# Attention layer with two gated branches, prompt pass and cached decode step

A Trainium2 kernel in Tile, and a series of changes to it. Each change is traced through the code, then its result is given.

`tile_order` lists 82 weight tiles; for each after the first three, which `mm` runs, `slot` runs 24 split-precision matmuls (high and low halves of weight and activation) on each of three 344-column chunks, in three parts. `part_end` closes a part: it calls `run_early`, which `slot` also calls before `evac`, then runs one attention phase (`lane_s`, `lane_t` or `lane_pv`), then the functions that `after` queued in `later`, then one step each of the `dec` and `mer` generators, and advances `now`. TensorE does the matmuls and transposes, ScalarE and VectorE evacuate PSUM and do the softmax work, GpSimd does subtractions and products, and the sync queue moves data. `tc.manual_schedule()` keeps each engine in code order, tags with fixed `bufs` share slots, and dependencies between engines follow the order in which the code writes and reads each tile. Branch outputs go through `o_dr` to `ev_z`, and the tail multiplies by the gates, projects and adds the residual.

## The inputs

The reference program's inputs, by name, type and shape:

~~~text
x_prompt: float32 [1, 1024, 1024]
x_sample: float32 [8, 1, 1024]
cache_a1_kv: float32 [1, 8, 128, 2, 8, 64]
cache_a2_kv: float32 [1, 8, 512, 2, 8, 64]
cache_a3_kv: float32 [1, 8, 2048, 2, 8, 64]
cache_b_kv: float32 [1, 8, 128, 2, 2, 64]
norm_gain: float32 [1, 1024]
w_in: float32 [1, 1024, 8448]
qk_norm_a: float32 [1, 3, 2, 64]
qk_norm_b: float32 [1, 2, 64]
b_sinks: float32 [1, 8]
w_branch_a: float32 [1, 512, 1024]
w_branch_b: float32 [1, 512, 1024]
w_out: float32 [1, 1024, 1024]
~~~

## The kernel

This version passes the check below.

~~~python
from contextlib import ExitStack
import numpy as np
import concourse.bass as bass
import concourse.tile as tile
from concourse import mybir
from concourse._compat import with_exitstack
from concourse.masks import make_identity
F32 = mybir.dt.float32
F32R = mybir.dt.float32r
BF16 = mybir.dt.bfloat16
AF = mybir.ActivationFunctionType
ALU = mybir.AluOpType
AX = mybir.AxisListType
PSUM = bass.MemoryType.PSUM
DRAM = bass.MemoryType.DRAM
D = 1024
T = 1024
NB = 8
TT = T + NB
KK = D // 128
CH = 344
NCH = 3
WIN = (128, 512, 2048)
DIL = (1, 4, 16)
KEEP = (128, 512, 1024)
EPS = 1e-6
NEG = -1e30
NT_IN = 66
NT_ALL = 82
def tile_order():
    g = [(k, 0, d) for d in range(8) for k in ("ga", "gb")]
    def gates(n):
        return [g.pop(0) for _ in range(n)]
    o = gates(3) + [("k", 3, 0), ("v", 3, 0), ("q", 3, 0)]
    for c in range(1, 4):
        o += gates(2) + [("q", 3, c)]
    o += gates(2)
    for c in range(4):
        for x in range(3):
            o += [("q", x, c), ("k", x, c), ("v", x, c)] + gates(1 if x == 1 else 0)
    o += gates(len(g))
    o += [("zb", 0, c) for c in range(4)]
    o += [("za", 0, c) for c in range(4)]
    o += [("br", 0, d) for d in range(8)]
    o += [("out", 0, d) for d in range(8)]
    return o
ORDER = tile_order()
def heads(g, c):
    return (2 * c, 2 * c + 1) if g < 3 else (c, 4 + c)
@with_exitstack
def hybrid_step(ctx: ExitStack, tc: tile.TileContext, a):
    nc = tc.nc
    ctx.enter_context(tc.manual_schedule())
    def pool(name, **kw):
        return ctx.enter_context(tc.tile_pool(name=name, bufs=1, **kw))
    cst = pool("cst")
    wp = pool("wp")
    hp = pool("hp")
    ps = pool("ps", space=PSUM)
    dr = pool("dr", space=DRAM)
    def psum(tag, bufs, dt=F32, name=None):
        return ps.tile([128, 512], dt, tag=tag, bufs=bufs, name=name or "ps_" + tag)
    ident = cst.tile([128, 128], F32, name="ident")
    make_identity(nc, ident)
    blk = cst.tile([128, 128], F32R, name="blk")
    gain = cst.tile([128, KK], F32, name="gain")
    qkg = cst.tile([128, 8], F32, name="qkg")
    eps = cst.tile([128, 1], F32, name="eps")
    sel = cst.tile([128, 8], F32, name="sel")
    selT = cst.tile([8, 128], F32, name="selT")
    dbias = cst.tile([128, 8, 8], F32, name="dbias")
    nsink = cst.tile([128, 8], F32, name="nsink")
    nc.vector.memset(eps, EPS)
    nc.scalar.preload_act_table_set("natural_log_exp_and_others")
    hi = hp.tile([128, KK, TT], F32R, name="h_hi")
    lo = hp.tile([128, KK, TT], F32R, name="h_lo")
    o_dr = dr.tile([8, 128, TT], F32, name="o_dr")
    st_dr = dr.tile([4, 3, T, 4], F32, name="st_dr")
    g_dr = {(k, d): dr.tile([128, TT], F32, name=f"{k}{d}_dr") for k in ("ga", "gb") for d in range(8)}
    sc_dr = dr.tile([8, 3, 2, T], F32, name="sc_dr")
    W = {}
    stage = {}
    def w_load(n, s=None):
        if n < NT_ALL:
            if s is None:
                s = wp.tile([128, KK, 128], F32, tag="ws", bufs=1, name="w_st")
            nc.sync.dma_start(s, a["w"][n])
            stage[n] = s
    def w_conv(n, pair=None):
        if n < NT_ALL:
            s = stage.pop(n)
            if pair:
                wh, wl = pair
            else:
                wh = wp.tile([128, KK, 128], F32R, tag="wh", bufs=2, name="w_hi")
                wl = wp.tile([128, KK, 128], F32R, tag="wl", bufs=2, name="w_lo")
            nc.scalar.activation(wh, s, AF.Copy)
            nc.gpsimd.tensor_tensor(wl, s, wh.bitcast(F32), op=ALU.subtract)
            W[n] = (wh, wl)
    def cache_copies():
        for g in (2, 1, 0):
            L = WIN[g]
            src, dst = a[f"ca{g}"], a[f"sa{g}"]
            step = 256
            for b in range(NB):
                for r in range(1, L, step):
                    e = min(r + step, L)
                    nc.sync.dma_start(dst[b, r - 1:e - 1], src[b, r:e])
                    yield
        nc.sync.dma_start(a["sb"][:, 0:127], a["cb"][:, 1:128])
        yield
    copies = cache_copies()
    bp = pool("bp")
    def rt(name):
        return bp.tile([128, TT], F32R, tag="B", bufs=18, name=name)
    def ft(name):
        return bp.tile([128, TT], F32, tag="B", bufs=18, name=name)
    ap2 = tc.alloc_tile_pool(name="att", bufs=1, reuse_waits="tile")
    def tmp(tag, shape, dt=F32, bufs=1):
        return ap2.tile(shape, dt, tag=tag, bufs=bufs, name=tag)
    xs = [ft(f"x{k}") for k in range(KK)]
    sq = [ft(f"xsq{k}") for k in range(3)]
    def x_load(j):
        for k in range(KK):
            nc.sync.dma_start(xs[k][:, j * CH:(j + 1) * CH], a["xT"][:, k, j * CH:(j + 1) * CH])
    def h_parts(j):
        c = slice(j * CH, (j + 1) * CH)
        sv = [sq[k // 3][:, (k % 3) * CH:(k % 3 + 1) * CH] for k in range(KK)]
        rs = []
        def square(k):
            nc.scalar.activation(sv[k], xs[k][:, c], AF.Square)
        def add(k):
            if k > 1:
                nc.vector.tensor_tensor(sv[k % 2], sv[k % 2], sv[k], op=ALU.add)
            if k == KK - 1:
                nc.vector.tensor_tensor(sv[0], sv[0], sv[1], op=ALU.add)
        def root():
            pm = psum("w", 4)
            nc.tensor.matmul(pm[:, :CH], ones, sv[0], start=True, stop=True)
            r = tmp("rn", [128, CH], bufs=2)
            t = tmp("sq", [128, CH])
            rsqrt_act(r, t, pm[:, :CH], D)
            rsqrt_dve(r, t, pm[:, :CH], D)
            rs.append(r)
        def scale(k):
            x = xs[k][:, c]
            nc.vector.scalar_tensor_tensor(x, x, gain[:, k:k + 1], rs[0], op0=ALU.mult, op1=ALU.mult)
            nc.scalar.activation(hi[:, k, c], x, AF.Copy)
            nc.gpsimd.tensor_tensor(lo[:, k, c], x, hi[:, k, c].bitcast(F32), op=ALU.subtract)
        return square, root, scale, add
    def rsqrt_act(r, t, ssq, n):
        nc.scalar.activation(r, ssq, AF.Ln, scale=1.0 / n, bias=eps)
        nc.scalar.activation(r, r, AF.Exp, scale=-0.5)
        nc.scalar.activation(t, r, AF.Square)
    def rsqrt_dve(r, t, ssq, n):
        nc.vector.scalar_tensor_tensor(t, ssq, n * EPS, t, op0=ALU.add, op1=ALU.mult)
        nc.vector.scalar_tensor_tensor(r, t, -3.0 * n, r, op0=ALU.add, op1=ALU.mult)
    def dense_ops(pt, n, ch, ks, src):
        wh, wl = W[n]
        s_hi, s_lo = src
        c = slice(ch * CH, (ch + 1) * CH)
        ops = []
        for k, sk in ks:
            ops += [(wh[:, k], s_hi(sk)[:, c]), (wh[:, k], s_lo(sk)[:, c]), (wl[:, k], s_hi(sk)[:, c])]
        N = len(ops)
        def one(i):
            nc.tensor.matmul(pt[:, :CH], ops[i][0], ops[i][1], start=(i == 0), stop=(i == N - 1))
        return [lambda i=i: one(i) for i in range(N)]
    later, early = {}, {}
    now = [0]
    gens = {"dec": [], "mer": []}
    def after(parts, f, first=False):
        (early if first else later).setdefault(now[0] + parts, []).append(f)
    def spawn(lane, g, parts=1):
        after(parts, lambda: gens[lane].append([g, 0]))
    def step_gen(lane):
        if gens[lane]:
            e = gens[lane][0]
            if e[1] > 0:
                e[1] -= 1
                return
            try:
                e[1] = (next(e[0]) or 1) - 1
            except StopIteration:
                gens[lane].pop(0)
    def run_early():
        for f in early.pop(now[0], ()):
            f()
    def part_end(in_att):
        run_early()
        if in_att:
            att_part(now[0] % 3)
        while now[0] in later:
            for f in later.pop(now[0]):
                f()
        if in_att:
            step_gen("dec")
            step_gen("mer")
        now[0] += 1
    jobs = []
    class Job:
        pass
    def prep_q(j, h):
        if h == 0:
            j.sq = []
        t = rt("q_st")
        j.sq.append(t)
        s = slice(64 * h, 64 * h + 64)
        r = slice(64 - 64 * h, 128 - 64 * h)
        v = j.view(j.q[s, :T])
        nc.scalar.activation(j.view_o(t[s, :T]), v, AF.Copy)
        nc.gpsimd.tensor_tensor(j.view_o(t[r, :T]), v, j.view_o(t[s, :T]).bitcast(F32), op=ALU.subtract)
    def prep_k(j):
        j.kh = rt("k_hi")
        nc.scalar.activation(j.view_o(j.kh[:, :T]), j.view(j.k[:, :T]), AF.Copy)
    def prep_kl(j):
        j.sk = [rt("k_st0"), rt("k_st1")]
        for h in range(2):
            s = slice(64 * h, 64 * h + 64)
            r = slice(64 - 64 * h, 128 - 64 * h)
            nc.vector.tensor_tensor(j.view_o(j.sk[h][s, :T]), j.view(j.k[s, :T]), j.view_o(j.kh[s, :T]).bitcast(F32), op=ALU.subtract)
            nc.sync.dma_start(j.sk[h][r, :T].bitcast(F32), j.kh[s, :T].bitcast(F32))
    def prep_v(j, half):
        if half == 0:
            j.vv = []
        j.vv.append(rt("v"))
        pt = psum("w", 4)
        for i in range(4):
            nc.tensor.transpose(pt[:, 128 * i:128 * i + 128], j.keys(j.v, 4 * half + i), ident)
        def split():
            pv = pt.rearrange("p (x e) -> p x e", e=64)
            o = j.vv[half][:, :T].rearrange("p (x l e) -> p x l e", l=2, e=64)
            nc.scalar.activation(o[:, :, 0], pv, AF.Copy)
            nc.vector.tensor_tensor(o[:, :, 1], pv, o[:, :, 0].bitcast(F32), op=ALU.subtract)
        after(1, split)
    def unit_blocks(g, i):
        if g == 2:
            return [(4 * i + b, 4 * i + b, 1) for b in range(4)]
        out = []
        for b in (2 * i, 2 * i + 1):
            first = b == 0 if g in (0, 3) else b % 2 == 0
            out.append((b, b, 1) if first else (b, b - 1, 2))
        return out
    class Unit:
        pass
    def make_units(j):
        us = []
        for h in range(2):
            for i in range(2 if j.g == 2 else 4):
                u = Unit()
                u.j, u.h, u.i = j, h, i
                u.blocks = unit_blocks(j.g, i)
                u.n = 128 * sum(b[2] for b in u.blocks)
                u.last = h == 1 and i == (1 if j.g == 2 else 3)
                us.append(u)
        return us
    def stage_s(u):
        j, h = u.j, u.h
        hd = heads(j.g, j.c)[h]
        s = slice(64 * h, 64 * h + 64)
        pt = psum("w", 4)
        u.p = tmp("P", [128, 512], bufs=3)
        o = 0
        for qb, kb, nk in u.blocks:
            q = slice(128 * qb, 128 * qb + 128)
            k = slice(128 * kb, 128 * (kb + nk))
            nc.tensor.matmul(pt[:, o:o + 128 * nk], j.sq[h][s, q], j.kh[s, k], start=True, stop=False)
            nc.tensor.matmul(pt[:, o:o + 128 * nk], j.sq[h][:, q], j.sk[h][:, k], start=False, stop=True)
            o += 128 * nk
        o = 0
        st = j.st
        for qb, kb, nk in u.blocks:
            c = slice(o, o + 128 * nk)
            bias = tab3[:, hd] if j.g == 2 else tab[:, hd, 256 - 128 * nk:]
            init = nsink[:, hd:hd + 1] if j.g == 3 else 3e38
            nc.vector.tensor_tensor_reduce(out=u.p[:, c], in0=pt[:, c], in1=bias, scale=-0.125, scalar=init,
                                           op0=ALU.add, op1=ALU.min, accum_out=st[:, qb, h:h + 1])
            o += 128 * nk
        def exps():
            o = 0
            for qb, kb, nk in u.blocks:
                c = slice(o, o + 128 * nk)
                nc.scalar.activation(u.p[:, c], u.p[:, c], AF.Exp, scale=-1.0, bias=st[:, qb, h:h + 1],
                                     accum_out=st[:, qb, 2 + h:3 + h])
                o += 128 * nk
        after(1, exps)
    pts = []
    def stage_t(u):
        j = u.j
        pt = psum("w", 4)
        for o in range(0, u.n, 128):
            nc.tensor.transpose(pt[:, o:o + 128], u.p[:, o:o + 128], ident)
        if not pts:
            pts.extend([(rt("pt_hi"), rt("pt_lo")) for _ in range(2)])
        qb, kb, nk = u.blocks[0]
        f = 128 * qb if j.g == 2 else 256 * qb - 128 * (nk - 1)
        def split():
            o = 0
            while o < u.n:
                (ph, pl), p0 = pts[(f + o) // T % len(pts)], (f + o) % T
                m = min(u.n - o, T - p0)
                nc.scalar.activation(ph[:, p0:p0 + m], pt[:, o:o + m], AF.Copy)
                nc.vector.tensor_tensor(pl[:, p0:p0 + m], pt[:, o:o + m], ph[:, p0:p0 + m].bitcast(F32), op=ALU.subtract)
                o += m
        after(1, split, True)
    ob = {}
    def stage_pv(u):
        j, h, i, g = u.j, u.h, u.i, u.j.g
        acts = []
        if g == 2:
            for b in range(4 * i, 4 * i + 4):
                acts.append((b, b, 1, 128 * b))
            acts.append(("end", i))
        elif g == 1:
            acts = [(2 * i, 2 * i, 2, 512 * i), (2 * i + 1, 2 * i + 1, 1, 512 * i + 256)]
            if i % 2:
                acts.append(("end", i // 2))
        else:
            acts = {0: [(0, 0, 2, 0)],
                    1: [(1, 1, 2, 256), (2, 2, 2, 512)],
                    2: [(3, 3, 1, 768), ("end", 0), (3, 4, 1, 896), (4, 4, 2, 1024)],
                    3: [(5, 5, 2, 1280), (6, 6, 2, 1536), (7, 7, 1, 1792), ("end", 1)]}[i]
        for act in acts:
            if act[0] == "end":
                evac_o(u, act[1])
                continue
            kb, qb, nq, f = act
            half = qb // 4
            first = half not in ob
            if first:
                ob[half] = psum("o", 2)
            pt = ob[half]
            c = slice(128 * (qb % 4), 128 * (qb % 4 + nq))
            (ph, pl), p0 = pts[f // T % len(pts)], f % T
            v0 = 256 * (kb % 4) + 128 * h
            for n, src in enumerate((ph, pl)):
                nc.tensor.matmul(pt[:, c], j.vv[kb // 4][:, v0:v0 + 128], src[:, p0:p0 + 128 * nq],
                                 start=(first and n == 0), stop=True, skip_group_check=True)
    def evac_o(u, half):
        j, h = u.j, u.h
        pt = ob.pop(half)
        if j.n is None:
            j.n = ft("n_t")
        t = tmp("ot", [64, 512])
        nc.scalar.activation(t, pt[64:128, :], AF.Copy)
        nc.vector.tensor_tensor(j.n[64 * h:64 * h + 64, 512 * half:512 * half + 512], pt[0:64, :], t, op=ALU.add)
    queue = []
    lanes = [[], []]
    def lane_pv(x):
        q = lanes[x]
        if q and q[0].t is not None and now[0] - q[0].t >= 2:
            u = q.pop(0)
            stage_pv(u)
            if u.last:
                after(2, u.j.done)
    def lane_t(x):
        for u in lanes[x]:
            if u.t is None:
                if now[0] - u.s >= 4:
                    stage_t(u)
                    u.t = now[0]
                return
    def lane_s(x):
        if queue:
            u = queue.pop(0)
            stage_s(u)
            u.s, u.t = now[0], None
            lanes[x].append(u)
    def att_part(part):
        if part == 0:
            lane_s(0)
        elif part == 1:
            lane_t(0)
        else:
            lane_pv(0)
    def merge(c, js):
        G = len(js)
        isb = js[0].g == 3
        oc = 4 + c if isb else c
        ml = tmp("ml", [128, 3, 8, 4], bufs=1)
        ss = tmp("mss", [128, 3, 8, 2], bufs=1)
        sm = tmp("msm", [128, 2, 8, 2], bufs=1)
        yield 2
        for x, j in enumerate(js):
            if j.g in (1, 2):
                d = st_dr[c, j.g]
                if j.g == 1:
                    nc.sync.dma_start(d.rearrange("(f p r) s -> p r f s", f=2, r=4),
                                      j.st.rearrange("p (r f) s -> p r f s", f=2))
                else:
                    v = d.rearrange("(s b w) x -> w s b x", b=8, w=2)
                    for w in range(2):
                        nc.sync.dma_start(v[w], j.st[64 * w:64 * w + 64])
        if not isb:
            yield 3
            for x in (1, 2):
                nc.sync.dma_start(ml[:, x], st_dr[c, js[x].g].rearrange("(b p) s -> p b s", p=128))
            yield 3
        if isb:
            j = js[0]
            hd = heads(3, c)
            for h in range(2):
                nc.scalar.activation(sm[:, 0, :, h], j.st[:, :, h], AF.Exp, bias=psink[:, hd[h]:hd[h] + 1])
            nc.vector.tensor_tensor(sm[:, 1], sm[:, 0], j.st[:, :, 2:4], op=ALU.add)
            nc.vector.reciprocal(ss[:, 0], sm[:, 1])
        else:
            nc.vector.tensor_copy(ml[:, 0], js[0].st)
            nc.vector.tensor_tensor(sm[:, 0], ml[:, 0, :, 0:2], ml[:, 1, :, 0:2], op=ALU.min)
            nc.vector.tensor_tensor(sm[:, 0], sm[:, 0], ml[:, 2, :, 0:2], op=ALU.min)
            for x in range(3):
                nc.vector.tensor_tensor(ss[:, x], sm[:, 0], ml[:, x, :, 0:2], op=ALU.subtract)
            nc.scalar.activation(ss, ss, AF.Exp)
            yield
            nc.vector.tensor_tensor(ml[:, :, :, 0:2], ss, ml[:, :, :, 2:4], op=ALU.mult)
            nc.vector.tensor_tensor(sm[:, 0], ml[:, 0, :, 0:2], ml[:, 1, :, 0:2], op=ALU.add)
            nc.vector.tensor_tensor(sm[:, 0], sm[:, 0], ml[:, 2, :, 0:2], op=ALU.add)
            nc.vector.reciprocal(sm[:, 1], sm[:, 0])
            nc.vector.tensor_tensor(ss, ss, sm[:, 1].unsqueeze(1).to_broadcast([128, 3, 8, 2]), op=ALU.mult)
        sr = tmp("msr", [128, 3, 2, 8], bufs=1)
        nc.vector.tensor_copy(sr[:, :G], ss[:, :G].rearrange("p g b h -> p g h b"))
        yield 3
        pm = psum("w", 4)
        n = 16 * G
        nc.tensor.transpose(pm[:n, :128], sr[:, :G].rearrange("p g h b -> p (g h b)"), ident)
        row = tmp("mrow", [48, 128], bufs=1)
        nc.vector.tensor_copy(row[:n], pm[:n, :128])
        yield 2
        d = sc_dr[oc]
        nc.sync.dma_start(d.rearrange("g h (b p) -> (g h b) p", p=128)[:n], row[:n])
        yield 3
        scs = []
        def load(quarter):
            sc = tmp("sc", [128, 3, 256], bufs=2)
            c0 = 256 * quarter
            for h in range(2):
                nc.sync.dma_start(sc[64 * h:64 * h + 64, :G], d[:G, h, c0:c0 + 256].partition_broadcast(64))
            scs.append(sc)
        load(0)
        load(1)
        yield 2
        for quarter in range(4):
            sc = scs[quarter]
            c0 = 256 * quarter
            for x, j in enumerate(js):
                if j.g == 1:
                    nv = j.n[:, :T].rearrange("p (r i) -> p i r", r=4)[:, 64 * quarter:64 * quarter + 64]
                    sv = sc[:, x].rearrange("p (i r) -> p i r", r=4)
                elif j.g == 2:
                    nv = j.n[:, :T].rearrange("p (r s) -> p s r", r=16)[:, 16 * quarter:16 * quarter + 16]
                    sv = sc[:, x].rearrange("p (s r) -> p s r", r=16)
                else:
                    nv = j.n[:, c0:c0 + 256]
                    sv = sc[:, x]
                eng = nc.vector if x == 0 else nc.gpsimd
                eng.tensor_tensor(sv, nv, sv, op=ALU.mult)
            if G == 3:
                nc.gpsimd.tensor_tensor(sc[:, 1], sc[:, 1], sc[:, 2], op=ALU.add)
                yield 2
                nc.vector.tensor_tensor(sc[:, 0], sc[:, 0], sc[:, 1], op=ALU.add)
            yield
            nc.sync.dma_start(o_dr[oc, :, c0:c0 + 256], sc[:, 0])
            if quarter < 2:
                load(quarter + 2)
            yield 1
        merged.add((oc, "m"))
    def dec_rows(srcs, g, c, kv=()):
        pm = psum("w", 4)
        for i, s in enumerate(srcs):
            nc.tensor.transpose(pm[:8, 128 * i:128 * i + 128], s[:, T:TT], ident)
        rs = []
        for i in range(len(srcs)):
            r = tmp("rw", [8, 128], bufs=14)
            nc.vector.tensor_copy(r, pm[:8, 128 * i:128 * i + 128])
            rs.append(r)
        for n, i in enumerate(kv):
            if g < 3:
                d = a[f"sa{g}"][:, WIN[g] - 1, n, 2 * c:2 * c + 2]
            else:
                d = a["sb"][:, 127, n]
            after(2, lambda d=d, r=rs[i]: nc.sync.dma_start(d.rearrange("b h e -> b (h e)"), r))
        return rs
    def dec_piece(g, c, kv):
        p = tmp("dkv", [128, 8, 128], bufs=2)
        if g < 3:
            src = a[f"ca{g}"]
            ap = bass.AP(tensor=src.tensor, offset=src.offset + kv * 512 + c * 128,
                         ap=[[8 * DIL[g] * 1024, 128], [DIL[g] * 1024, 8], [1, 128]])
        else:
            src = a["cb"]
            ap = bass.AP(tensor=src.tensor, offset=src.offset + kv * 128, ap=[[8 * 256, 128], [256, 8], [1, 128]])
        nc.sync.dma_start(p, ap)
        return p
    def dec_score(dj, x, g, c, qrow, krow):
        if x == 0:
            dj.sco = tmp("sco", [128, 3, 2, 8], bufs=2)
            dj.sls = tmp("sls", [8, 3, 2], bufs=2)
        kp = dec_piece(g, c, 0)
        yield 2
        pm = psum("w", 4)
        nc.tensor.matmul(pm[:, :128], selT, qrow, start=True, stop=True)
        yield
        qb = tmp("qb", [128, 128])
        nc.scalar.activation(qb, pm[:, :128], AF.Copy)
        t = krow if g < 3 else tmp("dvs", [8, 128])
        nc.vector.tensor_tensor(t, qrow, krow, op=ALU.mult)
        nc.vector.tensor_reduce(dj.sls[:, x], t.rearrange("p (h e) -> p h e", h=2), axis=AX.X, op=ALU.add)
        yield
        nc.gpsimd.tensor_tensor(kp, kp, qb.unsqueeze(1).to_broadcast([128, 8, 128]), op=ALU.mult)
        yield 4
        nc.vector.tensor_reduce(dj.sco[:, x].rearrange("p h k -> p k h"), kp.rearrange("p k (h e) -> p k h e", h=2), axis=AX.X, op=ALU.add)
        if x == 0 and g == 3:
            yield
    def decode(dj, c, gs, vrow, oc):
        G = len(gs)
        hd = heads(gs[0], c)
        sco, sls = dj.sco, dj.sls
        vps = [dec_piece(g, c, 1) for g in gs[:2]]
        for h in range(2):
            db = dbias[:, hd[h]].unsqueeze(1).to_broadcast([128, G, 8])
            nc.vector.scalar_tensor_tensor(sco[:, :G, h], sco[:, :G, h], 0.125, db, op0=ALU.mult, op1=ALU.add)
        nc.vector.tensor_scalar(sls[:, :G], sls[:, :G], 0.125, None, op0=ALU.mult)
        mx = tmp("dmx", [128, 2])
        nc.vector.tensor_reduce(mx, sco[:, :G].rearrange("p g h k -> p h g k"), axis=AX.XY, op=ALU.max)
        yield 2
        pm = psum("w", 4)
        nc.tensor.transpose(pm[:2, :128], mx, ident)
        m2 = tmp("dm2", [2, 8])
        nc.vector.tensor_reduce(m2, pm[:2, :128].rearrange("p (b k) -> p b k", b=8), axis=AX.X, op=ALU.max)
        yield 2
        pm = psum("w", 4)
        nc.tensor.transpose(pm[:8, :2], m2, ident[:2, :2])
        m8 = tmp("dm8", [8, 2])
        nc.vector.tensor_copy(m8, pm[:8, :2])
        for x in range(G):
            nc.vector.tensor_tensor(m8, m8, sls[:, x], op=ALU.max)
        if gs[0] == 3:
            for h in range(2):
                nc.vector.tensor_tensor(m8[:, h:h + 1], m8[:, h:h + 1], psink[:8, hd[h]:hd[h] + 1], op=ALU.max)
        nc.vector.tensor_tensor(sls[:, :G], sls[:, :G], m8.unsqueeze(1).to_broadcast([8, G, 2]), op=ALU.subtract)
        yield 2
        pm = psum("w", 4)
        nc.tensor.matmul(pm[:, :2], selT, m8, start=True, stop=True)
        yield
        nc.vector.tensor_copy(mx, pm[:, :2])
        for h in range(2):
            nc.vector.tensor_scalar(sco[:, :G, h], sco[:, :G, h], mx[:, h:h + 1], None, op0=ALU.subtract)
        yield
        nc.scalar.activation(sco[:, :G], sco[:, :G], AF.Exp)
        nc.scalar.activation(sls[:, :G], sls[:, :G], AF.Exp)
        if gs[0] == 3:
            es = tmp("des", [8, 2])
            for h in range(2):
                nc.scalar.activation(es[:, h:h + 1], m8[:, h:h + 1], AF.Exp, scale=-1.0, bias=psink[:8, hd[h]:hd[h] + 1])
        yield
        sm = tmp("dsm", [128, 2])
        nc.vector.tensor_reduce(sm, sco[:, :G].rearrange("p g h k -> p h g k"), axis=AX.XY, op=ALU.add)
        yield 2
        pm = psum("w", 4)
        nc.tensor.matmul(pm[:8, :2], sel, sm, start=True, stop=True)
        yield
        den = tmp("den", [8, 2])
        nc.vector.tensor_copy(den, pm[:8, :2])
        for x in range(G):
            nc.vector.tensor_tensor(den, den, sls[:, x], op=ALU.add)
        if gs[0] == 3:
            nc.vector.tensor_tensor(den, den, es, op=ALU.add)
        nc.vector.reciprocal(den, den)
        nc.vector.tensor_tensor(sls[:, :G], sls[:, :G], den.unsqueeze(1).to_broadcast([8, G, 2]), op=ALU.mult)
        yield 2
        pm = psum("w", 4)
        nc.tensor.matmul(pm[:, :2], selT, den, start=True, stop=True)
        yield
        nc.vector.tensor_copy(sm, pm[:, :2])
        for h in range(2):
            nc.vector.tensor_scalar(sco[:, :G, h], sco[:, :G, h], sm[:, h:h + 1], None, op0=ALU.mult)
        yield
        pr, pself = [], []
        for x, g in enumerate(gs):
            vp = vps[x]
            v4 = vp.rearrange("p k (h e) -> p k h e", h=2)
            nc.gpsimd.tensor_tensor(v4, v4, sco[:, x].rearrange("p h k -> p k h").unsqueeze(3).to_broadcast([128, 8, 2, 64]), op=ALU.mult)
            t = vrow[x] if g < 3 else tmp("dvs", [8, 128])
            nc.vector.tensor_tensor(t.rearrange("p (h e) -> p h e", h=2), vrow[x].rearrange("p (h e) -> p h e", h=2),
                                    sls[:, x].unsqueeze(2).to_broadcast([8, 2, 64]), op=ALU.mult)
            pself.append(t)
            yield 4
            t = tmp("dpr", [128, 128], bufs=3)
            nc.vector.tensor_reduce(t, vp.rearrange("p k e -> p e k"), axis=AX.X, op=ALU.add)
            pr.append(t)
            if x + 2 < G:
                yield 2
                vps.append(dec_piece(gs[x + 2], c, 1))
        yield 3
        pm = psum("w", 4)
        for x in range(G):
            nc.tensor.matmul(pm[:, :8], pr[x], sel, start=(x == 0), stop=False)
        for x in range(G):
            nc.tensor.matmul(pm[:, :8], pself[x], ident[:8, :8], start=False, stop=(x == G - 1))
        yield
        do = tmp("do", [128, 8])
        nc.vector.tensor_copy(do, pm[:, :8])
        yield 2
        nc.sync.dma_start(o_dr[oc, :, T:TT], do)
        merged.add((oc, "d"))
    cur = {}
    rows = {}
    def ev_qk(kind, g, c, ch, pt):
        if ch == 0:
            cur[kind, g, c] = ft(kind + "n")
        dst = cur[kind, g, c]
        col = slice(ch * CH, (ch + 1) * CH)
        gc = 2 * g + (kind == "k")
        s = tmp("sq", [128, CH])
        nc.scalar.activation(s, pt[:, :CH], AF.Square)
        nc.vector.tensor_scalar(dst[:, col], pt[:, :CH], qkg[:, gc:gc + 1], None, op0=ALU.mult)
        sh = tmp("sqh", [128, CH], F32R)
        sl = tmp("sql", [128, CH], F32R)
        nc.scalar.activation(sh, s, AF.Copy)
        after(0, lambda: nc.vector.tensor_tensor(sl, s, sh.bitcast(F32), op=ALU.subtract))
        def ssq():
            pm = psum("w", 4)
            nc.tensor.matmul(pm[:, :CH], blk, sh, start=True, stop=False)
            nc.tensor.matmul(pm[:, :CH], blk, sl, start=False, stop=True)
            r = tmp("rn", [128, CH], bufs=2)
            t = tmp("rt", [128, CH])
            rsqrt_act(r, t, pm[:, :CH], 64)
            def norm():
                rsqrt_dve(r, t, pm[:, :CH], 64)
                nc.vector.tensor_tensor(dst[:, col], dst[:, col], r, op=ALU.mult)
                if ch == NCH - 1:
                    after(1, lambda: after_qk(kind, g, c))
            after(2, norm)
        after(3, ssq)
    def keep_out(g, c, kv, t):
        if g < 3:
            nc.sync.dma_start(a[f"pa{g}"][c, kv], t[:, T - KEEP[g]:T])
        else:
            nc.sync.dma_start(a["pb"][kv], t[:, T - 128:T])
    bjob = {}
    def new_job(g, c):
        j = Job()
        j.g, j.c, j.n = g, c, None
        j.st = tmp("st", [128, 8, 4], bufs=6)
        def view(x):
            if g == 1:
                return x.rearrange("p (i r) -> p r i", r=4)
            if g == 2:
                return x.rearrange("p (s r) -> p r s", r=16)
            return x
        def view_o(x):
            if g == 1:
                return x.rearrange("p (r i) -> p r i", r=4)
            if g == 2:
                return x.rearrange("p (r s) -> p r s", r=16)
            return x
        def keys(x, b):
            if g == 1:
                return x[:, :T].rearrange("p (i r) -> p r i", r=4)[:, b // 2, 128 * (b % 2):128 * (b % 2) + 128]
            return x[:, 128 * b:128 * b + 128]
        j.view, j.view_o, j.keys = view, view_o, keys
        return j
    mjobs = {}
    preps = []
    def run_preps():
        if preps and not bq and not any(u.j.g == 3 for u in queue):
            j = preps.pop(0)
            prep_k(j)
            after(1, lambda: prep_kl(j))
            after(2, lambda: prep_q(j, 0))
            after(3, lambda: prep_q(j, 1))
    def after_qk(kind, g, c):
        if g < 3:
            if kind == "k":
                j = new_job(g, c)
                j.q, j.k = cur["q", g, c], cur.pop(("k", g, c))
                keep_out(g, c, 0, j.k)
                preps.append(j)
                cur["job", g, c] = j
                mjobs.setdefault(c, []).append(j)
                if g == 2:
                    j.done = lambda: spawn("mer", merge(c, mjobs.pop(c)), 1)
                else:
                    j.done = lambda: None
        else:
            if kind == "k":
                j = new_job(3, 0)
                j.k = cur[kind, g, c]
                keep_out(3, 0, 0, j.k)
                prep_k(j)
                after(1, lambda: prep_kl(j))
                bjob["k"] = j
            else:
                j = new_job(3, c)
                b = bjob["k"]
                j.q, j.kh, j.sk, j.vv = cur.pop(("q", g, c)), b.kh, b.sk, b.vv
                r = dec_rows([j.q], 3, c)
                dj = Job()
                spawn("dec", dec_score(dj, 0, 3, c, r[0], rows[3][0]), 1)
                spawn("dec", decode(dj, c, [3], [rows[3][1]], 4 + c), 4)
                j.done = lambda: spawn("mer", merge(c, [j]), 1)
                bq.append(j)
    bq = []
    def ev_v(g, c, ch, pt):
        if ch == 0:
            cur["v", g, c] = ft("v_t")
        v = cur["v", g, c]
        if g == 2:
            vr = v[:, :T].rearrange("p (r s) -> p s r", r=16)
            t = ch * CH
            while t < (ch + 1) * CH:
                r0 = t % 16
                m = min((ch + 1) * CH, T) - t
                o = t - ch * CH
                if t >= T:
                    m = TT - T
                    nc.scalar.activation(v[:, T:], pt[:, o:o + m], AF.Copy)
                elif r0 or m < 16:
                    m = min(16 - r0, m)
                    nc.scalar.activation(vr[:, t // 16, r0:r0 + m], pt[:, o:o + m], AF.Copy)
                else:
                    m = m // 16 * 16
                    nc.scalar.activation(vr[:, t // 16:(t + m) // 16], pt[:, o:o + m].rearrange("p (s r) -> p s r", r=16), AF.Copy)
                t += m
        else:
            nc.scalar.activation(v[:, ch * CH:(ch + 1) * CH], pt[:, :CH], AF.Copy)
        if ch == NCH - 1:
            def fin():
                cur.pop(("v", g, c))
                keep_out(g, c, 1, v)
                if g < 3:
                    j = cur.pop(("job", g, c))
                    j.v = v
                    r = dec_rows([cur.pop(("q", g, c)), j.k, v], g, c, (1, 2))
                    if g == 0:
                        cur["dj"] = Job()
                        cur["vr"] = []
                    cur["vr"].append(r[2])
                    spawn("dec", dec_score(cur["dj"], g, g, c, r[0], r[1]), 1)
                    wait = 6 if c == 0 and g == 0 else 0
                    after(wait + 1, lambda: queue.extend(make_units(j)))
                    if g == 2:
                        spawn("dec", decode(cur["dj"], c, [0, 1, 2], cur["vr"], c), 4)
                else:
                    j = bjob["k"]
                    j.v = v
                    wait = 0
                    rows[3] = dec_rows([cur.pop(("k", 3, 0)), v], 3, 0, (0, 1))
                after(wait + 1, lambda: prep_v(j, 0))
                after(wait + 2, lambda: prep_v(j, 1))
            after(1 if g < 3 else 6, fin)
    def pull_b():
        if bq and len(queue) < 6:
            j = bq.pop(0)
            prep_q(j, 0)
            after(2, lambda: prep_q(j, 1))
            after(2, lambda: queue.extend(make_units(j)))
    merged = set()
    oz = {}
    ab = {}
    def ev_z(k, ch, pt):
        if ch == 0:
            assert {(k, "m"), (k, "d")} <= merged, "a branch output is late"
            oz[k] = ft("oz")
            nc.sync.dma_start(oz[k], o_dr[k])
            ab[k] = (rt("ab_hi"), rt("ab_lo"))
        col = slice(ch * CH, (ch + 1) * CH)
        s = tmp("sq", [128, CH])
        o = oz[k][:, col]
        nc.scalar.activation(s, pt[:, :CH], AF.Sigmoid)
        nc.vector.tensor_tensor(s, s, pt[:, :CH], op=ALU.mult)
        nc.vector.tensor_tensor(o, o, s, op=ALU.mult)
        nc.scalar.activation(ab[k][0][:, col], o, AF.Copy)
        nc.gpsimd.tensor_tensor(ab[k][1][:, col], o, ab[k][0][:, col].bitcast(F32), op=ALU.subtract)
    def ev_g(kind, d, ch, pt):
        t = tmp(("sq", "rt", "rn")[ch], [128, CH], bufs=2 if ch == 2 else 1)
        nc.scalar.activation(t, pt[:, :CH], AF.Copy)
        nc.sync.dma_start(g_dr[kind, d][:, ch * CH:(ch + 1) * CH], t)
    tail = {}
    gates = {}
    def open_tail():
        tail["p"] = tc.alloc_tile_pool(name="tail", bufs=1, reuse_waits="tile")
    def g_load(d):
        if d < 8:
            for kind in ("ga", "gb"):
                t = gates[kind, d] = tail["p"].tile([128, TT], F32, tag="G", bufs=4, name="sg")
                nc.sync.dma_start(t, g_dr[kind, d])
                nc.scalar.activation(t, t, AF.Sigmoid)
    def ev_br(d, ch, pa, pb):
        col = slice(ch * CH, (ch + 1) * CH)
        m = tail["p"].tile([128, CH], F32, tag="mx", bufs=2, name="mx")
        t = tail["p"].tile([128, CH], F32, tag="mt", bufs=2, name="mt")
        nc.vector.tensor_tensor(m, pa[:, :CH], gates["ga", d][:, col], op=ALU.mult)
        nc.vector.tensor_tensor(t, pb[:, :CH], gates["gb", d][:, col], op=ALU.mult)
        nc.gpsimd.tensor_tensor(m, m, t, op=ALU.add)
        nc.scalar.activation(hi[:, d, col], m, AF.Copy)
        nc.vector.tensor_tensor(lo[:, d, col], m, hi[:, d, col].bitcast(F32), op=ALU.subtract)
    xres = {}
    def ev_out(d, ch, pt):
        if ch == 0:
            xres[d] = tail["p"].tile([128, TT], F32, tag="G", bufs=4, name="xres")
            nc.sync.dma_start(xres[d], a["xT"][:, d])
        col = slice(ch * CH, (ch + 1) * CH)
        nc.vector.tensor_tensor(xres[d][:, col], pt[:, :CH], xres[d][:, col], op=ALU.add)
        nc.sync.dma_start(a["yT"][d, :, col], xres[d][:, col])
    H = (lambda k: hi[:, k], lambda k: lo[:, k])
    def evac(n, ch, pt):
        kind, g, c = ORDER[n]
        if kind in ("q", "k"):
            ev_qk(kind, g, c, ch, pt)
        elif kind == "v":
            ev_v(g, c, ch, pt)
        elif kind == "za":
            ev_z(c, ch, pt)
        elif kind == "zb":
            ev_z(4 + c, ch, pt)
        elif kind in ("ga", "gb"):
            ev_g(kind, c, ch, pt)
        elif kind == "out":
            ev_out(c, ch, pt)
    def slot(n, ch):
        kind, g, c = ORDER[n]
        in_att = n < n_tail
        pb = None
        if kind == "br":
            pa, pb = psum("d", 2), psum("w", 4)
            srcA = (lambda k: ab[k][0], lambda k: ab[k][1])
            ops = dense_ops(pa, n, ch, [(k, k) for k in range(4)], srcA)
            ops += dense_ops(pb, n, ch, [(k, k) for k in range(4, 8)], srcA)
        else:
            pt = psum("d", 2)
            ops = dense_ops(pt, n, ch, [(k, k) for k in range(8)], H)
        if in_att:
            run_preps()
            pull_b()
        for part in range(3):
            for f in ops[8 * part:8 * part + 8]:
                f()
            if part < 2:
                part_end(in_att)
        run_early()
        if kind == "br":
            ev_br(c, ch, pa, pb)
        else:
            evac(n, ch, pt)
        part_end(in_att)
        if now[0] % 6 == 3 and now[0] > 18:
            next(copies, None)
    n_tail = ORDER.index(("br", 0, 0))
    tab = tmp("tab", [128, 8, 256], BF16)
    tab3 = tmp("tab3", [128, 8, 128], BF16)
    psink = tmp("psink", [128, 8])
    cf = ft("cf")
    ones, blk_f = cf[:, 0:128], cf[:, 128:256]
    def load_consts():
        nc.sync.dma_start(qkg, a["qkg"])
        nc.sync.dma_start(blk_f, a["blk"])
        nc.sync.dma_start(psink, bass.AP(tensor=a["sinks"].tensor, offset=a["sinks"].offset, ap=[[0, 128], [1, 8]]))
        nc.sync.dma_start(sel, a["sel"])
        nc.sync.dma_start(selT, a["selT"])
        nc.sync.dma_start(dbias, a["dbias"])
    def conv_consts():
        nc.vector.tensor_copy(blk, blk_f)
        nc.vector.tensor_scalar(qkg, qkg, -1.0 / 128, None, op0=ALU.mult)
        nc.vector.tensor_scalar(nsink, psink, -1.0, None, op0=ALU.mult)
    def load_tabs():
        for i in range(3):
            tf = ft("tab_f")
            src = a["tab"][:, 4 * i:4 * i + 4] if i < 2 else a["tab3"]
            dst = tab[:, 4 * i:4 * i + 4] if i < 2 else tab3
            nc.sync.dma_start(tf[:, :1024], src.rearrange("p h k -> p (h k)"))
            after(4 + 9 * i, lambda dst=dst, tf=tf: nc.vector.tensor_copy(dst.rearrange("p h k -> p (h k)"), tf[:, :1024]))
    nc.vector.memset(ones, 1.0)
    x_load(0)
    w_load(0)
    nc.sync.dma_start(gain, a["gain"])
    pair = [rt(f"w_{p}").rearrange("p (k m) -> p k m", m=129)[:, :, :128] for p in ("hi", "lo")]
    for n in (1, 2):
        w_load(n, ft("w_st").rearrange("p (k m) -> p k m", m=129)[:, :, :128])
    x_load(1)
    x_load(2)
    load_consts()
    NW = 3
    hs = [h_parts(ch) for ch in range(NCH)]
    def mm(n, ch, between=None):
        pt = psum("d", 2)
        for i, f in enumerate(dense_ops(pt, n, ch, [(k, k) for k in range(KK)], H)):
            if i == 6 and between:
                between()
            f()
        return lambda: evac(n, ch, pt)
    def scale_next(ch, ks):
        for k in ks:
            hs[ch][2](k)
            if ch + 1 < NCH:
                hs[ch + 1][0](k)
                for i in ([k - 2] if k < KK - 1 else [k - 2, k - 1, k]):
                    hs[ch + 1][3](i)
    for k in range(KK):
        hs[0][0](k)
        hs[0][3](k)
    nc.vector.tensor_scalar(gain, gain, -0.5 / D, None, op0=ALU.mult)
    for n in range(NW):
        w_conv(n, pair if n == 2 else None)
    w_load(NW)
    hs[0][1]()
    scale_next(0, range(KK))
    for ch in range(NCH):
        last = ch + 1 == NCH
        e = [mm(0, ch)]
        if ch:
            e2()
        e.append(mm(1, ch, None if last else hs[ch + 1][1]))
        e[0]()
        if last:
            conv_consts()
            w_conv(NW)
            w_load(NW + 1)
        else:
            scale_next(ch + 1, range(4))
        e2 = mm(2, ch)
        e[1]()
        if not last:
            scale_next(ch + 1, range(4, KK))
    e2()
    load_tabs()
    for n in range(NW, NT_ALL):
        for ch in range(NCH):
            if n == n_tail and ch == 0:
                assert not (queue or bq or any(lanes) or any(gens.values()) or later), "attention is late"
                ap2.release()
                open_tail()
                g_load(0)
                g_load(1)
            if ORDER[n][0] == "br" and ch == 2 and n > n_tail:
                g_load(ORDER[n][2] + 1)
            if ch == 0 and n not in W:
                w_conv(n)
                w_load(n + 1)
            if ch == 0 and n + 1 < NT_ALL and n + 1 not in W:
                after(1, lambda: w_conv(n + 1))
                after(6, lambda: w_load(n + 2))
            slot(n, ch)
    for _ in copies:
        pass
    tail["p"].release()
def _lay_in(i):
    f = np.float32
    x = np.concatenate([np.asarray(i["x_prompt"]).reshape(T, D), np.asarray(i["x_sample"]).reshape(NB, D)], 0)
    w_in = np.asarray(i["w_in"])[0]
    wa, wb = np.asarray(i["w_branch_a"])[0], np.asarray(i["w_branch_b"])[0]
    wo = np.asarray(i["w_out"])[0]
    r = np.arange(128)
    e64 = np.arange(64)
    A0, B0 = 0, 9 * 512
    ZA, ZB = B0 + 512 + 256, B0 + 512 + 256 + 512
    GA, GB = ZB + 512, ZB + 512 + 1024
    bcol = lambda c: np.concatenate([c * 64 + e64, (4 + c) * 64 + e64])
    ws = []
    for kind, g, c in ORDER:
        if kind == "br":
            rows_ = [wa[128 * k:128 * k + 128, 128 * c:128 * c + 128] for k in range(4)]
            rows_ += [wb[bcol(k), 128 * c:128 * c + 128] for k in range(4)]
            ws.append(np.stack(rows_, 1))
            continue
        if kind == "out":
            m = wo[:, 128 * c:128 * c + 128]
        else:
            if kind in "qkv":
                s = "qkv".index(kind)
                if g < 3:
                    cols = (3 * g + s) * 512 + 128 * c + r
                else:
                    cols = B0 + (bcol(c) if s == 0 else 512 + 128 * (s - 1) + r)
            else:
                cols = {"za": ZA + 128 * c + r, "zb": ZB + bcol(c), "ga": GA + 128 * c + r, "gb": GB + 128 * c + r}[kind]
            m = w_in[:, cols]
        ws.append(m.reshape(KK, 128, 128).transpose(1, 0, 2))
    slopes = 2.0 ** -(np.arange(8) + 1.0)
    delta = r[:, None] + 128 - np.arange(256)[None]
    ok = (delta >= 0) & (delta <= 128)
    tab = np.where(ok[:, None], -8.0 * slopes[None, :, None] * delta[:, None], 8 * NEG)
    d3 = r[:, None] - r[None]
    ok3 = (d3 >= 0) & (r[:, None] // 64 == r[None] // 64)
    tab3 = np.where(ok3[:, None], -8.0 * slopes[None, :, None] * d3[:, None], 8 * NEG)
    key = (r % 16)[:, None] * 8 + np.arange(8)[None]
    dbias = -slopes[None, :, None] * (128 - key)[:, None]
    sel = (r[:, None] // 16 == np.arange(8)[None]).astype(f)
    qa, qb = np.asarray(i["qk_norm_a"])[0], np.asarray(i["qk_norm_b"])[0]
    qk = np.concatenate([qa.reshape(6, 64), qb], 0)
    out = {
        "xT": x.reshape(TT, KK, 128).transpose(2, 1, 0),
        "w": np.stack(ws, 0),
        "gain": np.asarray(i["norm_gain"])[0].reshape(KK, 128).T,
        "qkg": np.concatenate([qk, qk], 1).T,
        "sinks": np.asarray(i["b_sinks"])[0],
        "tab": tab.astype(f), "tab3": tab3.astype(f), "dbias": dbias.astype(f),
        "sel": sel, "selT": sel.T,
        "blk": (r[:, None] // 64 == r[None] // 64).astype(f),
        "ca0": np.asarray(i["cache_a1_kv"])[0], "ca1": np.asarray(i["cache_a2_kv"])[0],
        "ca2": np.asarray(i["cache_a3_kv"])[0], "cb": np.asarray(i["cache_b_kv"])[0],
    }
    return {k: np.ascontiguousarray(v) for k, v in out.items()}
_OUTS = {
    "yT": (8, 128, TT),
    "pa0": (4, 2, 128, 128), "pa1": (4, 2, 128, 512), "pa2": (4, 2, 128, 1024), "pb": (2, 128, 128),
    "sa0": (NB, 128, 2, 8, 64), "sa1": (NB, 512, 2, 8, 64), "sa2": (NB, 2048, 2, 8, 64), "sb": (NB, 128, 2, 2, 64),
}
def _lay_out(o):
    y = o["yT"].reshape(D, TT).T
    res = [np.ascontiguousarray(y[:T])[None], np.ascontiguousarray(y[T:])[:, None]]
    for g in range(3):
        p = o[f"pa{g}"].reshape(4, 2, 2, 64, KEEP[g])
        if g == 2:
            v = p[:, 1].reshape(4, 2, 64, 16, 64).transpose(0, 1, 2, 4, 3).reshape(4, 2, 64, T)
            p = np.stack([p[:, 0], v], 1)
        p = p.transpose(4, 1, 0, 2, 3).reshape(KEEP[g], 2, 8, 64)
        res.append(np.ascontiguousarray(p)[None, None])
    p = o["pb"].reshape(2, 2, 64, 128).transpose(3, 0, 1, 2)
    res.append(np.ascontiguousarray(p)[None, None])
    res += [o["sa0"][None], o["sa1"][None], o["sa2"][None], o["sb"][None]]
    return tuple(res)
def kernel(**inputs):
    import concourse.bacc as _bacc
    from concourse.bass_utils import run_bass_kernel_spmd as _run
    nc = _bacc.Bacc("TRN2", target_bir_lowering=False, num_devices=1)
    arrays = _lay_in(inputs)
    args = {}
    for k, v in arrays.items():
        args[k] = nc.dram_tensor("in_" + k, v.shape, mybir.dt.from_np(v.dtype), kind="ExternalInput").ap()
    for k, s in _OUTS.items():
        args[k] = nc.dram_tensor("out_" + k, s, F32, kind="ExternalOutput").ap()
    with tile.TileContext(nc) as tc:
        hybrid_step(tc, args)
    r = _run(nc, [{"in_" + k: v for k, v in arrays.items()}], core_ids=[0])
    return _lay_out({k: r.results[0]["out_" + k] for k in _OUTS})
~~~

## The check

Each version is built for the chip and then run in the instruction-level simulator with its race detector on. The run must end, and the outputs must be finite and agree with the reference within bounds. A version can fail by a data race (a PSUM bank conflict among them), a semaphore race, a deadlock, NaN or inf, wrong values, a read of memory that it has not written, or a refusal by the build. The simulator fills memory that was never written with NaN and refuses most reads of bytes that still belong to an earlier tile. Tile gives a tile its slot at its first write; tiles of one tag take their slots in the order in which the code first writes them, while other ready work may be reordered; a deadlock over slots is found when the kernel is built.

## Change 1, to the kernel above

~~~diff
--- before.py
+++ after.py
@@ -291,7 +291,7 @@
         for o in range(0, u.n, 128):
             nc.tensor.transpose(pt[:, o:o + 128], u.p[:, o:o + 128], ident)
         if not pts:
-            pts.extend([(rt("pt_hi"), rt("pt_lo")) for _ in range(2)])
+            pts.append((rt("pt_hi"), rt("pt_lo")))
         qb, kb, nk = u.blocks[0]
         f = 128 * qb if j.g == 2 else 256 * qb - 128 * (nk - 1)
         def split():
@@ -837,7 +837,6 @@
                 f()
             if part < 2:
                 part_end(in_att)
-        run_early()
         if kind == "br":
             ev_br(c, ch, pa, pb)
         else:
~~~

The change allocates one `pts` pair instead of two and removes the `run_early` call that `slot` made before evacuation, leaving the one in `part_end`. Two things are to be checked: whether every `pts` column that `stage_pv` reads still holds the values its own unit's `split` wrote, and whether each `split`, now issued after `evac`, still precedes any reuse of its `w` PSUM tile.

Take the first g 3 job. Unit i has `split` due at part 41 + 3i and `stage_pv` at 44 + 3i, so part 50 holds unit 3's `split` and unit 2's `stage_pv`, in that order. With one pair, unit 3 writes columns 384–895, and unit 2's `(3, 3, 1, 768)` reads 768–895, meant to be unit 1's. That matmul now depends on unit 3's `split`.

`evac` opens no `w` tile itself; `ssq` is queued. Moving `split` behind it passes no `psum("w", 4)` call, so that place holds.

Part 50 is also chunk 1 of `("q", 3, 1)`. Its `sh` copy needs the only `sqh` slot, held by chunk 0 until `ssq` multiplies it, also in part 50. `ssq` stands behind unit 2's `stage_pv`, and the Trainium skill's "PSUM — Partial Sum Buffer" says matmuls keep program order. `stage_pv` waits for unit 3's `split`, whose activation stands behind `sh` in ScalarE's strict FIFO. The circle closes. The overwritten columns would also give wrong values, but the deadlock stops the build.

Verdict: it deadlocks.

Result: the version deadlocked.

~~~text
DeadlockException: Deadlock detected!
Tile sqh_1369 (needed by I-1371, InstActivation from kernel.py::618) is waiting for a slot of tag 'sqh' (without tag= or offset=, a tile's tag is its name) of pool 'att' (bufs=1); all of that tag's slots are held by sqh_1304.
If the tiles on a line above must be live at the same time, raise bufs= for their tag or give some of them another tag.
  line 1031, in kernel: with tile.TileContext(nc) as tc:
~~~

## Change 2, to the kernel above

~~~diff
--- before.py
+++ after.py
@@ -103,11 +103,16 @@
             src, dst = a[f"ca{g}"], a[f"sa{g}"]
             step = 256
             for b in range(NB):
-                for r in range(1, L, step):
-                    e = min(r + step, L)
-                    nc.sync.dma_start(dst[b, r - 1:e - 1], src[b, r:e])
+                for r in range(0, L - 1, step):
+                    m = min(step, L - 1 - r) * 1024
+                    o = b * L + r
+                    sides = [bass.AP(tensor=t.tensor, offset=t.offset + x * 1024, ap=[[m // 16, 16], [m // 32, 2], [1, m // 32]])
+                             for t, x in ((dst, o), (src, o + 1))]
+                    nc.sync.dma_start(*sides)
                     yield
-        nc.sync.dma_start(a["sb"][:, 0:127], a["cb"][:, 1:128])
+        sides = [t[:, x:x + 127].rearrange("b r v h e -> b (r v h e)").rearrange("b (s m) -> s b m", s=16)
+                 for t, x in ((a["sb"], 0), (a["cb"], 1))]
+        nc.sync.dma_start(*sides)
         yield
     copies = cache_copies()
     bp = pool("bp")
@@ -127,6 +132,7 @@
         c = slice(j * CH, (j + 1) * CH)
         sv = [sq[k // 3][:, (k % 3) * CH:(k % 3 + 1) * CH] for k in range(KK)]
         rs = []
+        late = []
         def square(k):
             nc.scalar.activation(sv[k], xs[k][:, c], AF.Square)
         def add(k):
@@ -146,7 +152,11 @@
             x = xs[k][:, c]
             nc.vector.scalar_tensor_tensor(x, x, gain[:, k:k + 1], rs[0], op0=ALU.mult, op1=ALU.mult)
             nc.scalar.activation(hi[:, k, c], x, AF.Copy)
-            nc.gpsimd.tensor_tensor(lo[:, k, c], x, hi[:, k, c].bitcast(F32), op=ALU.subtract)
+            late.append(k)
+            while late and (late[0] < k or k == KK - 1):
+                i = late.pop(0)
+                eng = nc.vector if i % (2 if j == NCH - 1 else 4) == 1 else nc.gpsimd
+                eng.tensor_tensor(lo[:, i, c], xs[i][:, c], hi[:, i, c].bitcast(F32), op=ALU.subtract)
         return square, root, scale, add
     def rsqrt_act(r, t, ssq, n):
         nc.scalar.activation(r, ssq, AF.Ln, scale=1.0 / n, bias=eps)
@@ -210,6 +220,21 @@
         v = j.view(j.q[s, :T])
         nc.scalar.activation(j.view_o(t[s, :T]), v, AF.Copy)
         nc.gpsimd.tensor_tensor(j.view_o(t[r, :T]), v, j.view_o(t[s, :T]).bitcast(F32), op=ALU.subtract)
+    def side(t):
+        return t[:, :T].rearrange("p (b l k) -> p b l k", l=2, k=128)
+    def prep_k2(j, y):
+        v = j.k[:, :T].rearrange("p (s r) -> p r s", r=16)[:, 8 * y:8 * y + 8].rearrange("p (b w) s -> p b w s", w=2)
+        if y == 0:
+            j.sk = [[rt("k_st") for _ in range(2)] for _ in range(2)]
+        for h in range(2):
+            s = slice(64 * h, 64 * h + 64)
+            r = slice(64 - 64 * h, 128 - 64 * h)
+            t = side(j.sk[h][y])
+            t4 = t.rearrange("p b l (w s) -> p b l w s", s=64)
+            nc.gpsimd.memset(t[r, :, 0].bitcast(F32), 0.0)
+            nc.scalar.activation(t4[s, :, 0], v[s], AF.Copy)
+            nc.vector.tensor_tensor(t4[s, :, 1], v[s], t4[s, :, 0].bitcast(F32), op=ALU.subtract)
+            nc.sync.dma_start(t[r, :, 1].bitcast(F32), t[s, :, 0].bitcast(F32))
     def prep_k(j):
         j.kh = rt("k_hi")
         nc.scalar.activation(j.view_o(j.kh[:, :T]), j.view(j.k[:, :T]), AF.Copy)
~~~

The change rewrites the cache copies as sixteen-way access patterns, defers the `lo` subtractions by one step and divides them between two engines, and adds the uncalled `side` and `prep_k2`. Two things are to be checked: whether each pair in `sides` covers exactly the shifted cache rows, and whether every deferred `lo` slice is written from the scaled `xs` before `dense_ops` matmuls read it.

A cache row is 2·8·64 = 1024 floats, and a piece has `m = min(step, L - 1 - r) * 1024` elements. Counts 16, 2 and `m // 32` with steps `m // 16`, `m // 32` and 1 walk `m` consecutive elements, since 32 divides `m`. The destination starts at row `o`, the source at `o + 1`. Pieces sum to 127, 256 + 255 and 7·256 + 255 rows, so rows 0 to L-2 are each written once and row L-1 stays with `dec_rows`. For `sb`, 127·256 = 32512 = 16·2032 on both sides.

`scale(k)` scales `xs[k]`, writes `hi`, appends `k`, then drains entries below `k`; at `k == KK - 1` it drains all. So `scale(7)` writes `lo` 6 and 7. `scale_next(0, range(KK))` precedes the first `mm(0, ch)`. For later chunks `range(4)` leaves entry 3, which `scale(4)` drains, and `range(4, KK)` finishes before the next pass's `mm(0, ch)`. The next chunk's `square` and `add`, issued in between, read other `xs` columns or `sq` and write `sq`. Each `lo` slice is therefore formed from scaled data before any matmul reads it.

Verdict: it passes the check.

Result: the version passed the check.

## Change 3, to the kernel above

~~~diff
--- before.py
+++ after.py
@@ -554,7 +554,7 @@
         yield
         sm = tmp("dsm", [128, 2])
         nc.vector.tensor_reduce(sm, sco[:, :G].rearrange("p g h k -> p h g k"), axis=AX.XY, op=ALU.add)
-        yield 2
+        yield 3
         pm = psum("w", 4)
         nc.tensor.matmul(pm[:8, :2], sel, sm, start=True, stop=True)
         yield
@@ -566,7 +566,7 @@
             nc.vector.tensor_tensor(den, den, es, op=ALU.add)
         nc.vector.reciprocal(den, den)
         nc.vector.tensor_tensor(sls[:, :G], sls[:, :G], den.unsqueeze(1).to_broadcast([8, G, 2]), op=ALU.mult)
-        yield 2
+        yield 3
         pm = psum("w", 4)
         nc.tensor.matmul(pm[:, :2], selT, den, start=True, stop=True)
         yield
@@ -587,6 +587,9 @@
             t = tmp("dpr", [128, 128], bufs=3)
             nc.vector.tensor_reduce(t, vp.rearrange("p k e -> p e k"), axis=AX.X, op=ALU.add)
             pr.append(t)
+            if x:
+                nc.gpsimd.tensor_tensor(pself[0], pself[0], pself[x], op=ALU.add)
+                nc.gpsimd.tensor_tensor(pr[0], pr[0], t, op=ALU.add)
             if x + 2 < G:
                 yield 2
                 vps.append(dec_piece(gs[x + 2], c, 1))
~~~

The change lengthens two yields in `decode` and adds GpSimd additions that accumulate later groups' `pself` and `pr` tiles into the first ones. Two things are to be checked: whether the closing matmuls into `pm` count each group's `pr` and `pself` exactly once, and whether the longer `dec` lane still empties before the assertions in `ev_z` and at `n_tail`.

For `gs` of `[0, 1, 2]` the loop runs x = 0, 1, 2, and the new lines add `t` into `pr[0]` and `pself[x]` into `pself[0]` at x = 1 and 2. After the loop `pr[0]` holds all three groups, while `pr[1]` and `pr[2]` still hold their own. The closing loops are unchanged: `for x in range(G)` multiplies every `pr[x]` by `sel` and every `pself[x]` by `ident[:8, :8]`, all into one accumulation in `pm`. The sum is group 0 once and groups 1 and 2 twice, cached and self terms alike. With `[3]` only x = 0 occurs, so that branch is right.

The longer `decode` takes 39 parts for three groups. For c = 3, `fin` runs at part 486, `dec_score` occupies 487 to 495 and `decode` 496 to 534. `ev_z` for k = 3 tests `merged` at part 560 and the tail assertion stands at 567, so the lane empties in time.

`do` carries the doubled groups into `o_dr[oc, :, T:TT]`, and the eight sample columns of `yT` come out wrong.

Verdict: it gives wrong values.

Result: the version gave wrong values.

~~~text
output 0 (1, 1024, 1024): relative error 2.794e-06 (under 2e-2 is asked for); farthest at (0, 235, 711): 8.503053665161133 for 8.503152847290039
output 1 (8, 1, 1024): relative error 5.841e-01 (under 2e-2 is asked for); farthest at (1, 0, 342): 18.665008544921875 for 10.278276443481445
output 2 (1, 1, 128, 2, 8, 64): relative error 4.393e-07 (under 2e-2 is asked for); farthest at (0, 0, 78, 0, 1, 3): 6.642691612243652 for 6.642702579498291
output 3 (1, 1, 512, 2, 8, 64): relative error 4.407e-07 (under 2e-2 is asked for); farthest at (0, 0, 150, 1, 3, 25): 3.7208681106567383 for 3.7208545207977295
output 4 (1, 1, 1024, 2, 8, 64): relative error 4.393e-07 (under 2e-2 is asked for); farthest at (0, 0, 799, 0, 5, 53): 2.321821689605713 for 2.32183575630188
[cut]
~~~

## Change 4, to the kernel above

~~~diff
--- before.py
+++ after.py
@@ -183,11 +183,9 @@
                 e[1] = (next(e[0]) or 1) - 1
             except StopIteration:
                 gens[lane].pop(0)
-    def run_early():
+    def part_end(in_att):
         for f in early.pop(now[0], ()):
             f()
-    def part_end(in_att):
-        run_early()
         if in_att:
             att_part(now[0] % 3)
         while now[0] in later:
@@ -291,7 +289,7 @@
         for o in range(0, u.n, 128):
             nc.tensor.transpose(pt[:, o:o + 128], u.p[:, o:o + 128], ident)
         if not pts:
-            pts.extend([(rt("pt_hi"), rt("pt_lo")) for _ in range(2)])
+            pts.append((rt("pt_hi"), rt("pt_lo")))
         qb, kb, nk = u.blocks[0]
         f = 128 * qb if j.g == 2 else 256 * qb - 128 * (nk - 1)
         def split():
@@ -837,7 +835,6 @@
                 f()
             if part < 2:
                 part_end(in_att)
-        run_early()
         if kind == "br":
             ev_br(c, ch, pa, pb)
         else:
~~~

The change inlines `run_early` into `part_end`, removes its call from `slot`, and allocates one `pts` pair instead of two. Two things are to be checked: whether each `split`, now issued after `evac` on a slot's last part, still precedes the `stage_pv` of its own unit, and whether no `split` overwrites `pts` columns that an earlier unit's `stage_pv` has yet to read.

`stage_t` queues `split` for `u.t + 1`, a part with `now[0] % 3 == 2`. `lane_pv` runs only in such parts and needs `now[0] - q[0].t >= 2`, so it reaches that unit at `u.t + 4`. A unit's `split` stands three parts ahead of its own `stage_pv`; this place holds.

At `u.t + 4` the next unit's `split` can be due too, and `part_end` runs it before `att_part`. In the first g 3 job, part 50 has unit 3's `split` writing columns 384–895 of the single pair, then unit 2's `stage_pv` reading 768–895, which unit 1 filled. The overwrite comes first, and the matmul must wait for it.

The same part is chunk 1 of `("q", 3, 1)`. `evac` has already put the copy into `sh` on ScalarE. It needs the one `sqh` slot, which chunk 0 holds until its `ssq` matmul. On TensorE that matmul is behind `stage_pv`; `stage_pv` waits for unit 3's ScalarE copy; that copy is behind `sh`. Neither engine can move. The lost columns would spoil values as well, but the build finds the deadlock before anything is simulated.

Verdict: it deadlocks.

Result: the version deadlocked.

~~~text
DeadlockException: Deadlock detected!
Tile sqh_1369 (needed by I-1371, InstActivation from kernel.py::616) is waiting for a slot of tag 'sqh' (without tag= or offset=, a tile's tag is its name) of pool 'att' (bufs=1); all of that tag's slots are held by sqh_1304.
If the tiles on a line above must be live at the same time, raise bufs= for their tag or give some of them another tag.
  line 1029, in kernel: with tile.TileContext(nc) as tc:
~~~
